# Two transformer layers: latent attention and mLSTM mixer, then routed experts

A Trainium2 kernel in Tile, and a series of changes to it. Each change is traced through the code, then its result is given.

For each of two layers, `run` calls `mixer` and then `moe`, each inside its own SBUF and PSUM pools, while the pools behind `cp`, `wp` and `dp` stay open throughout. `mixer` normalises the token tiles `X`, transposes them into `hh` and `hl`, and interleaves projections, mLSTM and attention as Python generators; its precise products are sums of three matmuls over high and low parts. `ada` computes modulation rows on TensorE, 2048 columns per call, and stores them in the DRAM tiles `ada_d`, from which later lines broadcast rows. `moe` gathers tokens, runs 32 experts in pairs, combines them into `X` and ends with layer-norm statistics that the next layer takes from `nlx`. Waits between engines are generated from recorded accesses, and a tile holds one of its tag's slots from its first write until its last accessor is done.

## The inputs

The reference program's inputs, by name, type and shape:

~~~text
x: float32 [1, 256, 1024]
c: float32 [1, 1024]
ctx: float32 [1, 256, 1024]
c_ctx: float32 [1024]
w_ada: float32 [2, 1024, 6144]
b_ada: float32 [2, 6144]
w_in: float32 [2, 1024, 4272]
b_gates: float32 [2, 16]
w_uq: float32 [2, 384, 768]
w_uk: float32 [2, 256, 512]
w_uv: float32 [2, 256, 512]
g_qn: float32 [2, 384]
g_kvn: float32 [2, 256]
g_mh: float32 [2, 512]
w_bo_mla: float32 [2, 512, 1024]
w_bo_mlstm: float32 [2, 512, 1024]
w_out: float32 [2, 1024, 1024]
ln1_g: float32 [2, 1024]
ln1_b: float32 [2, 1024]
w_rg: float32 [2, 1024, 4]
b_rg: float32 [2, 4]
w_re: float32 [2, 1024, 32]
b_re: float32 [2, 32]
w_e_gate: float32 [2, 32, 1024, 256]
w_e_up: float32 [2, 32, 1024, 256]
w_e_down: float32 [2, 32, 256, 1024]
ln2_g: float32 [2, 1024]
ln2_b: float32 [2, 1024]
~~~

## The kernel

This version passes the check below. Parts that the changes do not touch are left out, as marked.

~~~python
import math
from contextlib import ExitStack
import numpy as np
import concourse.bass as bass
import concourse.tile as tile
from concourse import mybir
F32 = mybir.dt.float32
F32R = mybir.dt.float32r
BF16 = mybir.dt.bfloat16
I32 = mybir.dt.int32
AF = mybir.ActivationFunctionType
OP = mybir.AluOpType
AX = mybir.AxisListType
D = 1024
NCTX = 256
T = 512
NT = 4
L = 2
DIN = 4272
E = 32
EPS = 1e-6
ALPHA = (2 * L) ** 0.25
SCALE = 96 ** -0.5
GUESS = float(0x5F3759DF - 2 ** 22 - 2 ** 31)
BIG = 1e30
NSTAT = 2048
C_ID, C_CAPF, C_CAPB, C_TRI, C_IOTA, C_QTAB, C_CK, C_SK, C_MISC = (
    0, 128, 256, 384, 512, 768, 1280, 1408, 1536)
M_SID, M_SGN, M_I4, M_I32, M_E64, M_T64, M_OB = 0, 1, 33, 37, 69, 101, 108
N_MISC = 128
N_CST = C_MISC + N_MISC
# ... lines 32 to 62 left out
INS = ["x", "c", "ctx", "c_ctx", "w_ada", "b_ada", "w_in", "b_gates", "w_uq", "w_uk", "w_uv", "g_qn", "g_kvn",
       "g_mh", "w_bo_mla", "w_bo_mlstm", "w_out", "ln1_g", "ln1_b", "w_rg", "b_rg", "w_re", "b_re",
       "w_e_gate", "w_e_up", "w_e_down", "ln2_g", "ln2_b"]
NA = 0
# ... lines 67 to 69 left out
IA = 0
GP = 5
class Kern:
    NW = 4
    NU = 40
    NST = 12
    NPM = 4
    UW = 516
# ... lines 78 to 83 left out
    def dump(self, name, ap):
        if name in self.dbg:
            self.nc.gpsimd.dma_start(out=self.dbg[name], in_=ap)
    def u(self, dt=F32, name="u"):
        return self.mp.tile([128, self.UW], dt, tag="u", name=name, bufs=self.NU)[:, 0:512]
    def st(self, dt=F32, name="st"):
        return self.cp.tile([128, 512], dt, tag="st", name=name, bufs=self.NST)
    def pm(self, dt=F32, name="pm"):
        return self.cp.tile([128, 512], dt, tag="pm", name=name, bufs=self.NPM)
    def sm(self, shape, name, dt=F32, bufs=3):
        return self.cur.tile(shape, dt, tag="sm_" + name, name=name, bufs=bufs)
    def ps(self, kind="g", dt=F32):
        return self.pp.tile([128, 512], dt, tag="ps_" + kind, name="ps_" + kind, bufs=self.PSB[kind])
    def w(self, name="w"):
        if self.half is None:
            t = self.wp.tile([128, 2048], F32, tag="W", name=name, bufs=self.NW)
# ... lines 100 to 103 left out
    def wm(self, name="w"):
        self.wi += 1
        i = self.wi % (self.NW + self.NW2 + len(self.spare))
        if i >= self.NW + self.NW2:
            return self.spare[i - self.NW - self.NW2]
        if i >= self.NW:
            return self.w2(name)
        return self.wp.tile([128, 2048], F32, tag="W", name=name, bufs=self.NW)
    def w2(self, name="w2"):
        return self.ep.tile([128, 2048], F32, tag="W2", name=name, bufs=self.NW2)
    def rsqrt(self, out, v, name):
        self.newton(out, v, self.sm(list(v.shape), name + "_ra"))
    def newton(self, out, v, a):
        nc = self.nc
        nc.vector.tensor_scalar(out.bitcast(I32), v.bitcast(I32), -0.5, GUESS, op0=OP.mult, op1=OP.add)
        for _ in range(3):
            if v.shape[1] == 1:
                nc.vector.tensor_scalar(a, out, v, out, op0=OP.mult, op1=OP.mult)
            else:
                nc.vector.tensor_tensor(out=a, in0=out, in1=out, op=OP.mult)
                nc.vector.tensor_tensor(out=a, in0=a, in1=v, op=OP.mult)
            nc.vector.scalar_tensor_tensor(out, a, -1.5, out, op0=OP.add, op1=OP.mult)
    def sub(self, out, a, b):
        self.rr += 1
        eng = self.nc.gpsimd if self.rr % 3 == 0 else self.nc.vector
        eng.tensor_tensor(out=out, in0=a, in1=b, op=OP.subtract)
# ... lines 130 to 135 left out
        def view(t):
            v = t[0:pn]
            if len(src.shape) == 3:
                v = v.rearrange("p (a b) -> p a b", a=src.shape[1])
            return v
# ... lines 141 to 152 left out
    def split_ps(self, src, hi, lo):
        self.nc.scalar.activation(hi, src, AF.Copy)
        self.nc.vector.tensor_tensor(out=lo, in0=src, in1=hi.bitcast(F32), op=OP.subtract)
    def mm3(self, out, terms):
        n = len(terms)
        for i, (ah, al, bh, bl) in enumerate(terms):
            self.nc.tensor.matmul(out, lhsT=ah, rhs=bh, start=(i == 0), stop=False)
            self.nc.tensor.matmul(out, lhsT=ah, rhs=bl, start=False, stop=False)
            self.nc.tensor.matmul(out, lhsT=al, rhs=bh, start=False, stop=(i == n - 1))
    def ln_stats(self, xs, eps=EPS):
        nc = self.nc
        n = len(xs)
# ... lines 165 to 176 left out
    def ln_scale(self, x):
        (mean, r), = self.ln_stats([x])
        nb = self.ss_tile([128, 1], "nb")
        self.nc.vector.scalar_tensor_tensor(nb, mean, -1.0, r, op0=OP.mult, op1=OP.mult)
        return r, nb
    def ss_tile(self, shape, name):
        return self.cp.tile(shape, F32, tag="ln_" + name, name="ln_" + name, bufs=5)
# ... lines 184 to 197 left out
    def router_weights(self, l):
        nc, I = self.nc, self.I
        self.wr = wr = self.cp.tile([128, 8, 36], F32, tag="wr", name="wr", bufs=1)
        self.br = self.cp.tile([128, 36], F32, tag="br", name="br", bufs=1)
# ... lines 202 to 205 left out
        self.lgt = self.cp.tile([128, NT, 36], F32, tag="lgt", name="lgt", bufs=1)
    def logits(self, ts, out):
        nc = self.nc
        for t in ts:
# ... lines 210 to 226 left out
    def halves2(self, x):
        return [x[:, 0:1024], x[:, 1024:2048]]
    def halves(self, x):
        return [x[:, 0:512], x[:, 512:1024]]
    def run(self):
        tc, nc, I = self.tc, self.nc, self.I
        with ExitStack() as ctx:
            self.cp = ctx.enter_context(tc.tile_pool(name="const", bufs=1))
            self.wp = ctx.enter_context(tc.tile_pool(name="wslots", bufs=self.NW))
            self.dp = ctx.enter_context(tc.tile_pool(name="dram", bufs=1, space=bass.MemoryType.DRAM))
            self.cur = self.cp
            self.setup()
            for l in range(L):
                self.l = l
                self.PSB = {"g": 2, "a": 3, "t": 2, "d": 1}
                self.half, self.wi = None, -1
                self.NU = 34 if l == L - 1 else 40
                with tc.tile_pool(name=f"mix{l}", bufs=1, reuse_waits="tile") as self.mp, \
                        tc.tile_pool(name=f"psx{l}", bufs=1, space=bass.MemoryType.PSUM, reuse_waits="tile") as self.pp:
                    self.cur = self.mp
                    self.mixer(l)
                if self.stop == f"mix{l}":
                    return
                self.PSB = {"g": 1, "a": 2, "t": 2, "d": 3}
                self.NW2 = 9 if l == L - 1 else 7
                self.spare = [self.X01] if l == L - 1 else []
                with tc.tile_pool(name=f"moe{l}", bufs=1, reuse_waits="tile") as self.ep, \
                        tc.tile_pool(name=f"psm{l}", bufs=1, space=bass.MemoryType.PSUM, reuse_waits="tile") as self.pp:
                    self.cur = self.ep
                    self.moe(l)
                if self.stop == f"moe{l}":
                    return
    def setup(self):
        nc, I = self.nc, self.I
        cst = self.cst = self.cp.tile([128, N_CST - C_CAPF], F32, name="cst")
        self.X01 = self.cp.tile([128, 2 * D], F32, name="X01")
        self.X = [self.X01[:, t * D:(t + 1) * D] if t < 2 else self.cp.tile([128, D], F32, name=f"X{t}") for t in range(NT)]
        self.cr = self.cp.tile([128, 2, 8], F32, name="cr")
        nc.sync.dma_start(out=self.cr[:, 0], in_=I["c_ctx"].rearrange("(p k) -> p k", k=8))
        nc.sync.dma_start(out=self.cr[:, 1], in_=I["c"].rearrange("o (p k) -> p (o k)", k=8))
        for t in range(NT):
            src = I["ctx"] if t < 2 else I["x"]
            nc.scalar.dma_start(out=self.X[t], in_=src[0, (t % 2) * 128:(t % 2) * 128 + 128, :])
            if t == 0:
                self.ident = self.cp.tile([128, 128], F32, name="ident")
# ... lines 272 to 275 left out
        self.identr = self.cp.tile([64, 64], F32R, name="identr")
        nc.scalar.activation(self.identr, self.ident[0:64, 0:64], AF.Copy)
        self.sT = self.cp.tile([128, 8, 32], F32, name="sT")
        nc.gpsimd.memset(self.sT, 0.0)
        th = self.sm([128, 2, 8], "th")
        nc.scalar.activation(th, self.cr, AF.Tanh, scale=0.5)
        nc.vector.scalar_tensor_tensor(th, th, 1.0, self.cr, op0=OP.add, op1=OP.mult)
        nc.vector.tensor_scalar(self.sT[:, :, 0:2].rearrange("p k r -> p r k"), th, 0.5, None, op0=OP.mult)
        self.h2_d = [self.dp.tile([(NT - 2 * l) * 128, D], F32, name=f"h2d{l}") for l in range(L)]
        self.ada_d = [self.dp.tile([2, 6 * D], F32, name=f"ada{l}") for l in range(L)]
        self.eps = {}
        for e in (EPS, EPS / ALPHA ** 2):
            self.eps[e] = self.cp.tile([128, 1], F32, name=f"eps{len(self.eps)}")
            nc.gpsimd.memset(self.eps[e], e)
        self.zeros = self.cp.tile([128, 1], F32, name="zeros")
        nc.gpsimd.memset(self.zeros, 0.0)
        self.trib = self.cp.tile([128, 128], BF16, name="trib")
        self.onesb = self.cp.tile([128, 128], BF16, name="onesb")
        nc.vector.memset(self.onesb, 1.0)
        self.zr = self.zeros[0:64].to_broadcast([64, 512])
        self.small = []
        for l in range(L):
            bg, gq, gk = (self.cp.tile([128, w], F32, name=f"{nm}{l}") for nm, w in (("bg", 16), ("gq", 3), ("gk", 2)))
            self.bcast(bg, I["b_gates"][l])
            nc.gpsimd.dma_start(out=gq, in_=I["g_qn"][l].rearrange("(k p) -> p k", p=128))
            nc.gpsimd.dma_start(out=gk, in_=I["g_kvn"][l].rearrange("(k p) -> p k", p=128))
            self.small.append((bg, gq, gk))
        self.ss = [self.cp.tile([128, 2, 2, 8], F32, name=f"ss{l}") for l in range(L)]
    def ada(self, l, g, late=False):
        nc, I = self.nc, self.I
        wv = I["w_ada"][l].rearrange("(p k) n -> k p n", k=8)
        ps = self.ps("d")
        def bias():
            bt = self.pm(name="bada") if late else (self.u(name="bada") if first else self.w("bada")[:, 0:512])
            for c in range(4):
                a = g * 2048 + c * 512
                (nc.gpsimd if late else nc.sync).dma_start(out=bt[32 * c:32 * c + 32],
                                                           in_=I["b_ada"][l, a:a + 512].partition_broadcast(32))
            return bt
        first = l == 0 and g == 0
        bt = bias() if first else None
        for kb in range(8):
            if late:
                t = self.wm("wada")
                wt = self.halves2(t)
            else:
                wt = [self.w("wada") for c in range(2)]
            for c in range(2):
                d = nc.sync.dma_start(out=wt[c], in_=wv[kb][:, g * 2048 + c * 1024:g * 2048 + c * 1024 + 1024])
                if late:
                    self.tc.keep_in_program_order(d)
            for c in range(4):
                nc.tensor.matmul(ps[32 * c:32 * c + 32], lhsT=self.sT[:, kb],
                                 rhs=wt[c // 2][:, (c % 2) * 512:(c % 2) * 512 + 512],
                                 start=(kb == 0), stop=(kb == 7))
            if kb < 7:
                yield
        bt = bias() if bt is None else bt
        nc.vector.tensor_tensor(out=bt, in0=ps, in1=bt, op=OP.add)
        if g == 0:
            self.ada_cols(l, bt)
        for r in range(2):
            dst = self.ada_d[l][r:r + 1, g * 2048:g * 2048 + 2048].rearrange("o (c n) -> (o c) n", c=4)
            (nc.gpsimd if l else nc.sync).dma_start(out=dst, in_=bt[r:128:32])
        yield
    def ada_cols(self, l, o):
        nc = self.nc
# ... lines 343 to 350 left out
    def ada_row(self, l, r, w):
        return self.ada_d[l][r, w * D:(w + 1) * D]
    def bcast(self, dst, row):
        self.nc.gpsimd.dma_start(out=dst, in_=row.partition_broadcast(128))
    @staticmethod
    def drain(g):
        for _ in g:
            pass
    @staticmethod
    def chain(*gs):
        for g in gs:
            yield from g
    @staticmethod
    def weave(main, steps, fills):
        done = [0.0] * len(fills)
        for i in range(steps):
            next(main, None)
            for j, (g, n) in enumerate(fills):
                want = n * (i + 1) / steps
                while done[j] < want:
                    done[j] += 1
                    next(g, None)
    def load_cols(self, src, c0, n, extra=None):
        nk = src.shape[0] // 128
        tot = n + (extra[1] if extra else 0)
        kt = 1024 // tot
        kt = 4 if kt >= 4 else kt
        sv = src.rearrange("(k p) n -> p k n", p=128)
        res = []
        for k in range(0, nk, kt):
            v = self.w("wc")[:, 0:kt * tot].rearrange("p (k n) -> p k n", k=kt)
            for o, c, m in [(0, c0, n)] + ([(n, *extra)] if extra else []):
                self.nc.sync.dma_start(out=v[:, :, o:o + m], in_=sv[:, k:k + kt, c:c + m])
            res.append(v)
        return res
    def wsplit(self, vs, cols=None, far=False):
        res = []
        for v in vs:
            if cols is not None:
                v = v[:, :, cols]
            nk, n = v.shape[1:]
            step = 512 // n
            for k in range(0, nk, step):
                m = min(step, nk - k)
                h, lo = self.split_sb(v[:, k:k + m], "ws", not far, far)
                res += [(h[:, i], lo[:, i]) for i in range(m)]
        return res
    def mixer(self, l):
        tc, nc, I = self.tc, self.nc, self.I
        last = l == L - 1
        QT = [2, 3] if last else [0, 1, 2, 3]
        nq = len(QT) * 128
        q0 = QT[0] * 128
        mp = self.mp
        win = I["w_in"][l]
        run = self.drain
        hh = mp.tile([128, 8, 512], F32R, tag="hT", name="hTh", bufs=2)
        hl = mp.tile([128, 8, 512], F32R, tag="hT", name="hTl", bufs=2)
        def tm(v, toks, ws=None):
            ws = ws or self.wsplit(v)
            n = v[0].shape[2]
            for t in toks:
                p = self.ps("g")
                s = slice(t * 128, t * 128 + 128)
                self.mm3(p[:, 0:n], [(hh[:, k, s], hl[:, k, s], ws[k][0], ws[k][1]) for k in range(8)])
                yield t, p
        def start_tiles():
            k2 = [self.u(name="kd") for i in range(2)]
            V1.extend(mp.tile([128, self.UW], F32, tag="u", name="v1", bufs=self.NU).rearrange("p (a b) -> p a b", a=NT)
                      for h in range(4))
            for h in range(4):
                nc.gpsimd.memset(V1[h][:, :, 128:129], 1.0)
            return (self.sm([128, NT, 48], "krg", bufs=1),
                    {t: k2[t // 2][:, (t % 2) * 256:(t % 2) * 256 + 256] for t in range(NT)}, k2)
        def kr_out(t, p):
            nc.scalar.activation(kd[t][:, 128:256], p[:, 0:128], AF.Copy)
            nc.vector.tensor_copy(krg[:, t], p[:, 128:176])
        def mv_out(c, t, p):
            for i in range(2):
                nc.scalar.activation(V1[2 * c + i][:, t, 0:128], p[:, i * 128:i * 128 + 128], AF.Copy)
        V1 = []
        xT = {}
        if l == 0:
            ada0 = self.ada(0, 0)
            next(ada0)
        else:
            vkr = self.load_cols(win, 512, 160, (2208, 96))
            wkr = self.wsplit(vkr)
            krg, kd, kd2 = start_tiles()
            vv = [self.load_cols(win, 1184 + c * 256, 256) for c in range(2)]
            wmv = []
        for t in range(NT):
            r, nb = self.nlx[t] if l else self.ln_scale(self.X[t])
            ts = slice(t * 128, t * 128 + 128)
            for g in range(2):
                xn = (self.u if l else self.st)(name="xn")
                nc.scalar.activation(xn, self.X[t][:, g * 512:g * 512 + 512], AF.Identity, scale=r, bias=nb)
                p = self.ps("t")
                for k in range(4):
                    nc.tensor.transpose(p[:, k * 128:(k + 1) * 128], xn[:, k * 128:(k + 1) * 128], self.ident)
                if l == 0:
                    xT[t, g] = self.u(name="xT")
                    nc.scalar.activation(xT[t, g], p, AF.Copy)
                    continue
                oh, ol = hh[:, 4 * g:4 * g + 4, ts], hl[:, 4 * g:4 * g + 4, ts]
                pv = p.rearrange("p (k c) -> p k c", k=4)
                h = self.pm(name="h").rearrange("p (k c) -> p k c", k=4)
                ss = self.ss[l]
                for k in range(4):
                    k8 = 4 * g + k
                    sc, sh = ss[:, t // 2, 1, k8:k8 + 1], ss[:, t // 2, 0, k8:k8 + 1]
                    if k < 2:
                        nc.scalar.activation(h[:, k], pv[:, k], AF.Identity, scale=sc, bias=sh)
                    else:
                        nc.vector.tensor_scalar(h[:, k], pv[:, k], sc, sh, op0=OP.mult, op1=OP.add)
                nc.scalar.activation(oh, h, AF.Copy)
                self.sub(ol, h, oh.bitcast(F32))
            if l:
                if t == 0:
                    wmv = [self.wsplit(v, None, True) for v in vv]
                kr_out(t, next(tm(vkr, [t], wkr))[1])
                for c in range(2):
                    mv_out(c, t, next(tm(vv[c], [t], wmv[c]))[1])
        if l == 0:
            run(ada0)
            tc.keep_in_program_order(nc.sync.dma_start(out=self.cst, in_=I["cst"][:, C_CAPF:]))
            nc.vector.tensor_copy(self.trib, self.cst[:, C_TRI - C_CAPF:C_TRI - C_CAPF + 128])
            vkr = self.load_cols(win, 512, 160, (2208, 96))
            wkr = self.wsplit(vkr)
            ss = self.ss[l]
            for k in range(8):
                h = self.pm(name="h")
                c = slice(k % 4 * 128, k % 4 * 128 + 128)
                for t in range(NT):
                    s = slice(t * 128, t * 128 + 128)
                    sc, sh = ss[:, t // 2, 1, k:k + 1], ss[:, t // 2, 0, k:k + 1]
                    if t == 3:
                        nc.gpsimd.tensor_scalar(h[:, s], xT[t, k // 4][:, c], sc, sh, op0=OP.mult, op1=OP.add)
                    elif t == 1:
                        nc.scalar.activation(h[:, s], xT[t, k // 4][:, c], AF.Identity, scale=sc, bias=sh)
                    else:
                        nc.vector.tensor_scalar(h[:, s], xT[t, k // 4][:, c], sc, sh, op0=OP.mult, op1=OP.add)
                nc.scalar.activation(hh[:, k], h, AF.Copy)
                self.sub(hl[:, k], h, hh[:, k].bitcast(F32))
                self.dump(f"h{k}", h)
        def cm(v, b, toks0, n):
            ws = self.wsplit(v, slice(b * 128, b * 128 + 128))
            p = self.ps("g")
            s = slice(toks0, toks0 + n)
            self.mm3(p[:, 0:n], [(ws[k][0], ws[k][1], hh[:, k, s], hl[:, k, s]) for k in range(8)])
            return p
        if l == 0:
            krg, kd, kd2 = start_tiles()
            for t, p in tm(vkr, range(NT), wkr):
                kr_out(t, p)
        gen = self.gates(l, krg[:, :, 32:48])
        next(gen)
        mq, mk = [], []
        GN = 2 * l
        for dst, c0, t0, n, sc in ((mk, 928, 0, T, 1.0), (mq, 672, q0, nq, 0.125)):
            v = self.load_cols(win, c0, 256)
            for b in range(2):
                p = cm(v, b, t0, n)
                a = self.u(name="mqk")
                nc.scalar.activation(a[:, 0:n], p[:, 0:n], AF.Copy, scale=sc)
                dst.append(a)
                if (dst is mk, b) == ((True, 1), (False, 0), (False, 1))[GN]:
                    next(gen)
        tpo = [self.u(name="tpo").rearrange("p (a b) -> p a b", a=4) for h in range(4)]
        def mv_cols():
            for c in range(0 if l else 2):
                v = self.load_cols(win, 1184 + c * 256, 256)
                for t, p in tm(v, range(NT)):
                    mv_out(c, t, p)
                    yield
        def po_cols():
            for c in range(2):
                v = self.load_cols(win, 1696 + c * 256, 256)
                for t, p in tm(v, QT):
                    for i in range(2):
                        nc.scalar.activation(tpo[2 * c + i][:, t], p[:, i * 128:i * 128 + 128], AF.Tanh, scale=0.5)
                    yield
        qd = {}
        def kd_cols():
            for t in QT:
                qd[t] = self.u(name="qd")
            v = self.load_cols(win, 256, 256)
            for t, p in tm(v, range(NT)):
                if t in QT:
                    nc.scalar.activation(qd[t][:, 256:384], p[:, 0:128], AF.Copy)
                nc.vector.tensor_copy(kd[t][:, 0:128], p[:, 128:256])
                yield
        def qd_cols():
            v = self.load_cols(win, 0, 256)
            for t, p in tm(v, QT):
                nc.scalar.activation(qd[t][:, 0:256], p[:, 0:256], AF.Copy)
                yield
        def gate_cols(i, tg):
            for b2 in range(4):
                va = self.load_cols(win, (2224, 3248)[i] + b2 * 256, 256)
                for b in range(2):
                    p = cm(va, b, q0, nq)
                    if not last:
                        tg[2 * b2 + b] = self.u(name="tg")
                    elif b == 0:
                        a = self.u(name="tg")
                        tg.update({2 * b2: a[:, 0:256], 2 * b2 + 1: a[:, 256:512]})
                    nc.scalar.activation(tg[2 * b2 + b], p[:, 0:nq], AF.Tanh, scale=0.5)
                    yield
        def gated(i, src, stash, ahead=None):
            tgs = {} if ahead is None else ahead
            cols = gate_cols(i, tgs) if ahead is None else None
            for b2 in range(4):
                vo = self.load_cols(I[("w_bo_mla", "w_bo_mlstm")[i]][l], b2 * 256, 256)
                for b in range(2):
                    if cols:
                        next(cols)
                        yield
                    tg = tgs[2 * b2 + b]
                    ws = self.wsplit(vo, slice(b * 128, b * 128 + 128))
                    p = self.ps("g")
                    self.mm3(p[:, 0:nq], [(ws[k][0], ws[k][1], src[k][0][:, 0:nq], src[k][1][:, 0:nq])
                                          for k in range(4)])
                    nc.vector.scalar_tensor_tensor(tg, tg, 1.0, p[:, 0:nq], op0=OP.add, op1=OP.mult)
                    stash(2 * b2 + b, tg)
                    yield
        yB, yh, yl = {}, {}, {}
        def fin(m, tg):
            nc.gpsimd.tensor_tensor(out=tg, in0=tg, in1=yB[m], op=OP.add)
            yh[m], yl[m] = self.split_sb(tg, "y")
            if l == 0:
                self.dump(f"y{m}", tg)
        fill = mv_cols()
        for _ in range(4):
            next(fill, None)
        gates = next(gen)
        run(fill)
        hmT = [None] * 4
        A = self.mla_setup(l, QT, qd, kd, krg[:, :, 0:32])
        tgB = {} if last else None
        parts = {"p": po_cols, "k": kd_cols, "K": A["kvn"], "v": A["kv"], "q": qd_cols, "Q": A["qnn"], "n": A["qn"],
                 "g": lambda: gate_cols(1, tgB)}
        fill = [parts[x]() for x in ("kKqQpvng" if last else "kKqQpvn")]
        fill = self.chain(*fill)
        fill2 = self.chain(*[self.ada(0, g) for g in (1, 2)]) if l == 0 else self.ada(1, 2)
        mlstm = self.mlstm(l, QT, gates, mq, mk, V1, tpo, hmT)
        self.weave(mlstm, 10, [(fill, 32 if last else 34), (fill2, 8 if last else 16)])
        run(fill)
        run(fill2)
        oT = [None] * 4
        fill = gated(1, hmT, lambda m, tg: yB.__setitem__(m, tg), tgB)
        ada10 = self.ada(1, 0) if l == 0 else iter(())
        att = A["attend"](oT)
        next(att)
        run(mlstm)
        self.weave(att, 7, [(fill, 10 if last else 14), (ada10, NA)])
        run(att)
        run(fill)
        wo = [[], []]
        kinds = sorted(set(t // 2 for t in QT))
        rows = {}
        def load_rows():
            rows["g"] = self.rows_of(I["ln1_g"][l], "lg", self.u)
            rows["b"] = self.rows_of(I["ln1_b"][l], "lb", self.u)
            for r in kinds:
                rows[r] = self.rows_of(self.ada_row(l, r, 2), "g1", self.u)
        LR = 16 - 16 * l
        def out_cols():
            for c in range(4):
                v, = self.load_cols(I["w_out"][l][c * 256:(c + 1) * 256], 0, 512)
                wo[0].extend(self.split_sb(v[:, k], "wo") for k in range(2))
                yield
        fill = out_cols()
        for i, _ in enumerate(gated(0, oT, fin)):
            if i == LR:
                load_rows()
            if i % 2 and i > 8:
                next(fill, None)
        run(fill)
        if LR > 15:
            load_rows()
        lg, lb, g1 = rows["g"], rows["b"], rows
        self.h2 = {}
        self.router_weights(l)
        self.tab = {r: [self.rows_of(self.ada_row(l, r, w), "tab", self.st) for w in (4, 3)] for r in kinds}
        wh = mp.tile([128, 8, 512], F32R, tag="hT", name="woh", bufs=2)
        wl = mp.tile([128, 8, 512], F32R, tag="hT", name="wol", bufs=2)
        for c, v in enumerate(self.load_cols(I["w_out"][l], 512, 512)):
            for k in range(2):
                k8 = 2 * c + k
                nc.scalar.activation(wh[:, k8], v[:, k], AF.Copy)
                self.sub(wl[:, k8], v[:, k], wh[:, k8].bitcast(F32))
                wo[1].append((wh[:, k8], wl[:, k8]))
        for x in [x for r in kinds for x in self.tab[r][0]]:
            nc.vector.tensor_scalar(x, x, 1.0, None, op0=OP.add)
        def project(t, h):
            hs = slice(h * 512, h * 512 + 512)
            s = slice((t - QT[0]) * 128, (t - QT[0]) * 128 + 128)
            X = self.X[t][:, hs]
# ... lines 650 to 652 left out
            nc.vector.scalar_tensor_tensor(a, p, 0.5 / ALPHA, g1[t // 2][h], op0=OP.mult, op1=OP.mult)
            eng = nc.vector if t == QT[-1] and h else nc.gpsimd
            return eng.tensor_tensor(out=X, in0=X, in1=a, op=OP.add)
        def norms(ts):
            for t, (mean, r) in zip(ts, self.ln_stats([self.X[t] for t in ts], EPS / ALPHA ** 2)):
                X2 = self.halves(self.X[t])
                self.affine(X2, X2, mean, r, lg, lb, str(t) in F1)
            for t, (mean, r) in zip(ts, self.ln_stats([self.X[t] for t in ts])):
                tab = self.tab[t // 2]
                self.h2[t] = [self.st(name="h2") for _ in range(2)]
                self.affine(self.h2[t], self.halves(self.X[t]), mean, r, tab[0], tab[1], str(t) in F2)
                for g in range(2):
# ... lines 665 to 721 left out
        def unrev(dst, src, p0, s0, fn):
            for lo, hi in ((0, 256), (256, 512)):
                rv = slice(hi - 1, lo - 1 if lo else None, -1)
                fn(dst[p0:p0 + 32, lo:hi], src[s0:s0 + 32, rv])
# ... lines 726 to 735 left out
        def neg(o, i):
            nc.vector.tensor_scalar(o, i, -1.0, None, op0=OP.mult)
# ... lines 738 to 754 left out
    def mlstm(self, l, QT, gates, mq, mk, V1, tpo, out):
# ... lines 756 to 763 left out
        P = {}
        def weights(h):
# ... lines 766 to 775 left out
            for s in range(NT):
# ... lines 777 to 787 left out
                for d in range(2):
# ... lines 789 to 791 left out
                    def cols(a, e, o):
                        return slice(o + (a - js[0]) * 128, o + (e - js[0]) * 128)
                    def runs(ts):
                        r = []
                        for t in ts:
# ... lines 797 to 835 left out
        def finish(h, hm):
            if l == 0:
                self.dump(f"hm{h}", hm)
            v, r = self.sm([128, nqt], "hv"), self.sm([128, nqt], "hr")
            nc.vector.tensor_scalar(v, mean[:, h, q0:4, 1], EPS, 0.5, op0=OP.add, op1=OP.mult)
            self.rsqrt(r, v, "hrs")
            nc.vector.tensor_scalar(r, r, 0.5, None, op0=OP.mult)
            g = gm[:, h * 128:(h + 1) * 128]
            p = self.ps("t")
            for i, t in enumerate(QT):
                nc.vector.scalar_tensor_tensor(tpo[h][:, t], tpo[h][:, t], 1.0, g, op0=OP.add, op1=OP.mult)
                nc.vector.tensor_scalar(hm[:, t], hm[:, t], mean[:, h, t, 0:1], r[:, i:i + 1], op0=OP.subtract, op1=OP.mult)
            nc.gpsimd.tensor_tensor(out=hm[:, q0:4], in0=hm[:, q0:4], in1=tpo[h][:, q0:4], op=OP.mult)
            for i, t in enumerate(QT):
                nc.tensor.transpose(p[:, i * 128:(i + 1) * 128], hm[:, t], self.ident)
            hi, lo = self.pair(nq, "hmT")
            self.split_ps(p[:, 0:nq], hi, lo)
            out[h] = (hi, lo)
# ... lines 854 to 864 left out
    def mla_setup(self, l, QT, qd, kd, kr):
# ... lines 866 to 871 left out
        S = {}
        def normed(src, ts, n, name):
            ms, rr = sm([128, len(ts)], name, bufs=1), sm([128, len(ts)], name + "r", bufs=1)
            for i, t in enumerate(ts):
# ... lines 876 to 889 left out
        def kv_norm():
            normed(kd, list(range(NT)), 256, "kms")
            yield
        def qn_norm():
            normed(qd, QT, 384, "qms")
            yield
# ... lines 896 to 939 left out
        def qn_part():
            S["qn"] = []
            for k in range(3):
                S["qn"].append(tposed(qd, k, QT, gq[:, k:k + 1]))
                yield
# ... lines 945 to 965 left out
        PT = {}
        def soft(h):
            for grp in ([0, 1], [2], [3]):
# ... lines 969 to 981 left out
                P = self.u(name="P")
# ... lines 983 to 1038 left out
    def route(self, l, QT):
# ... lines 1040 to 1042 left out
        V = nc.vector
        def tt(name, a, b, op, sh=None, dt=F32):
            o = sm(sh or list(a.shape), name, dt, bufs=1)
            V.tensor_tensor(out=o, in0=a, in1=b, op=op)
            return o
        def red(name, a, op):
            o = sm(list(a.shape[:-1]), name, bufs=1)
            V.tensor_reduce(out=o, in_=a, axis=AX.X, op=op)
            return o
        def row(off, w):
            return misc[:, off:off + w][:, None, :].to_broadcast([128, n, w])
        def col(a, w):
            return a[:, :, None].to_broadcast([128, n, w])
        def first(name, eq, tab, w, o, m):
            V.tensor_reduce(out=m, in_=tt(name + "c", eq, row(tab, w), OP.mult), axis=AX.X, op=OP.min)
            V.tensor_tensor(out=o, in0=row(tab, w), in1=col(m, w), op=OP.is_equal)
# ... lines 1059 to 1122 left out
    def route_rows(self, l, q, cum, n):
        nc, sm, misc, V = self.nc, self.sm, self.misc, self.nc.vector
        rows = self.ep.tile([128, 4, n * 128], F32, tag="rows", name="rows", bufs=1)
# ... lines 1126 to 1144 left out
    def moe(self, l):
        tc, nc, I, sm, ep = self.tc, self.nc, self.I, self.sm, self.ep
        last = l == L - 1
        QT = [2, 3] if last else [0, 1, 2, 3]
        n = len(QT)
        N = n * 128
# ... lines 1151 to 1153 left out
        for r in kinds:
            g2[r] = self.rows_of(self.ada_row(l, r, 5), "g2",
                                 lambda name: ep.tile([128, 512], F32, tag="g2", name=name, bufs=n))
# ... lines 1157 to 1187 left out
        def load_indexed(ob, new=None):
            def part(dst, i, o):
                nc.gpsimd.indirect_dma_start(out=dst, out_offset=None, in_=we[i],
                                             in_offset=bass.IndirectOffsetOnAxis(ap=idx[:, ob:ob + 1], axis=0),
                                             element_offset=o)
            W, Wd = {}, {}
            if new is None:
                for k in range(8):
                    wt = self.st(name="wx")
                    for i in range(2):
                        part(wt[:, i * 256:i * 256 + 256], i, k * 256)
                    W[0, k] = wt.rearrange("p (g n) -> p g n", g=2)
                for c in range(2):
                    for h in range(2):
                        Wd[0, c, h] = self.st(name="wx")
                        part(Wd[0, c, h], 2, c * 1024 + h * 512)
                return W, Wd
            for c in range(2):
                wt = new("wx")
                for i in range(2):
                    part(wt[:, i * 1024:i * 1024 + 1024], i, c * 1024)
                wv = wt.rearrange("p (g k n) -> p g k n", g=2, k=4)
                for k in range(4):
                    W[0, 4 * c + k] = wv[:, :, k]
            wt = new("wx")
            for c in range(2):
                part(wt[:, c * 1024:c * 1024 + 1024], 2, c * 1024)
                for h in range(2):
                    Wd[0, c, h] = wt[:, c * 1024 + h * 512:c * 1024 + h * 512 + 512]
            return W, Wd
        iot = ep.tile([128, N], F32, name="iot")
# ... lines 1219 to 1221 left out
        xrs = [ep.tile([128, D], F32, tag=f"xr{i}", name="xr", bufs=1) for i in range(3)]
# ... lines 1223 to 1235 left out
        def turn(x, m):
            xs = ep.tile([128, 8, 128], F32, tag="xs", name="xs", bufs=2)
# ... lines 1238 to 1245 left out
        def place(s0):
            Pm = ep.tile([128, N], F32R, tag="pmr", name="pmr", bufs=3)
# ... lines 1248 to 1251 left out
        def who(s0, sfx=""):
            o = []
            for nm, by in (("tk", lambda c: iot[:, 0:N]), ("ws", lambda c: rows[:, 2 + c, 0:N])):
                v = sm([128, 3], nm + sfx, bufs=1 if sfx else 4)
                for c in range(2):
                    b_ = self.pm(name="pb")
                    nc.vector.scalar_tensor_tensor(b_[:, 0:N], rows[:, c, 0:N], float(s0), by(c),
                                                   op0=OP.is_equal, op1=OP.mult, accum_out=v[:, c:c + 1])
                nc.vector.tensor_tensor(out=v[:, 2:3], in0=v[:, 0:1], in1=v[:, 1:2], op=OP.add)
                o.append(v[:, 2:3])
            return o
# ... lines 1263 to 1273 left out
        def hidden(si, ne):
# ... lines 1275 to 1278 left out
            hT_ = sm([128, 2, 128], "hidT", bufs=2)
            nc.scalar.activation(hT_[:, :, 0:m], t[:, 0:256].rearrange("p (c s) -> p c s", c=2)[:, :, 0:m], AF.Copy)
            return hT_
        def down(hT_, W, ne):
            m = 64 * ne
            yh, yl = ([self.st(F32R, nm) for h in range(2)] for nm in ("yh", "yl"))
            for h in range(2):
                p = self.ps("a")
# ... lines 1287 to 1293 left out
        def combine(parts, sums=None):
            for i, t in enumerate(QT):
                for h in range(2):
                    hs = slice(h * 512, h * 512 + 512)
                    p = self.ps("d")
                    for j, (Pm, yh, yl, m) in enumerate(parts):
                        lt = Pm[0:m, i * 128:i * 128 + 128]
                        nc.tensor.matmul(p, lhsT=lt, rhs=yh[h][0:m], start=(j == 0), stop=False)
                        nc.tensor.matmul(p, lhsT=lt, rhs=yl[h][0:m], start=False, stop=(j == len(parts) - 1))
                    a = self.pm(name="acc") if sums else ep.tile([128, 512], F32, tag="acc", name="acc", bufs=2)
                    nc.vector.tensor_tensor(out=a, in0=p, in1=g2[t // 2][h], op=OP.mult)
                    X = self.X[t][:, hs]
                    if sums:
                        nc.vector.scalar_tensor_tensor(X, a, 1.0, X, op0=OP.mult, op1=OP.add,
                                                       accum_out=sums[t][:, h:h + 1])
                    else:
                        nc.gpsimd.tensor_tensor(out=X, in0=X, in1=a, op=OP.add)
                    yield
        def stats(X, nm, eps):
            v, a, r = (self.ss_tile([128, 2], x) for x in "var")
            q, v, a, r0, r = v[:, 1:2], v[:, 0:1], a[:, 0:1], r[:, 0:1], r[:, 1:2]
            junk = self.cp.tile([128, 1024], BF16, tag="st", name="junk", bufs=self.NST)
            nc.scalar.activation(junk, X, AF.Square, bias=nm, accum_out=q)
            nc.scalar.activation(r0, q, AF.Sqrt, scale=1.0 / D, bias=self.eps[eps])
            nc.vector.tensor_scalar(v, q, -0.5 / D, -0.5 * eps, op0=OP.mult, op1=OP.add)
            nc.vector.reciprocal(r0, r0)
            nc.vector.tensor_scalar(a, r0, v, r0, op0=OP.mult, op1=OP.mult)
            nc.vector.scalar_tensor_tensor(r, a, 1.5, r0, op0=OP.add, op1=OP.mult)
            return r
        def extra(ob, new=None):
            W, Wd = load_indexed(ob, new)
            tok, ws = who(NSTAT + 64 * ob, "" if new else "x")
            xs = turn(gather(tok, 64, None if new else xrs[2]), 64)
            yh, yl = down(hidden(up(xs, W, 1, ws), 1), Wd, 1)
            self.drain(combine([(place(NSTAT + 64 * ob), yh, yl, 64)]))
        done = []
        hid = None
        comb = iter(())
        def finish(hid):
            hT_, j = hid
            Pm = place(128 * j)
            yh, yl = down(hT_, load_down([2 * j, 2 * j + 1], j == E // 2 - 1), 2)
            done.append((Pm, yh, yl, 128))
        rows, idx, cnt = self.route_rows(l, q, cum, n)
        def fetch(j):
            tok, ws = who(128 * j)
            return ws, gather(tok, 128)
        got = {0: fetch(0)}
        eng = mybir.EngineType
        nov = nc.values_load(cnt[0:1, 0:1], engines=(eng.PE, eng.Activation, eng.DVE, eng.Pool), min_val=0, max_val=16)
        o0, om = (0, 8) if last else (1, 16)
        def more(ob):
            with tc.If(nov > ob):
# ... lines 1347 to 1351 left out
        with tc.manual_schedule(engines={eng.PE}):
            xs = turn(got[0][1], 128)
            for j in range(E // 2):
                W = load([2 * j, 2 * j + 1])
# ... lines 1356 to 1361 left out
                if j + 1 < E // 2:
                    xs = turn(got[j + 1][1], 128)
                if len(done) == 2 or last and done and j == E // 2 - 1:
                    self.drain(comb)
                    comb = combine(done)
                    done = []
                for _ in range(n):
                    next(comb, None)
                hid = hidden(si, 2), j
                if j == 3:
                    self.drain(comb)
                    if not last:
                        extra(0, self.wm)
        finish(hid)
        warm = self.ss_tile([128, 1], "nb")
        nc.scalar.activation(warm, self.eps[EPS], AF.Sqrt)
        ln2 = self.wm("ln2")
        for i, nm in enumerate(("ln2_g", "ln2_b")):
            nc.sync.dma_start(out=ln2[:, i * D:i * D + D], in_=I[nm][l].partition_broadcast(128))
        lg, lb = ln2[:, 0:D], ln2[:, D:2 * D]
        self.drain(comb)
        sums = {t: sm([128, 3], "sum", bufs=n) for t in QT}
        comb = combine(done, sums)
        for t in QT:
            for h in range(2):
                next(comb)
            X = self.X[t]
            nm, s2 = self.ss_tile([128, 4], "mv")[:, 0:1], sums[t][:, 2:3]
            nc.vector.tensor_scalar(nm, sums[t][:, 0:1], sums[t][:, 1:2], -1.0 / D, op0=OP.add, op1=OP.mult)
            r = stats(X, nm, EPS / ALPHA ** 2)
            nc.vector.scalar_tensor_tensor(X, X, nm, lg, op0=OP.add, op1=OP.mult)
            if last:
                for h in range(2):
                    hs = slice(h * 512, h * 512 + 512)
                    nc.vector.scalar_tensor_tensor(X[:, hs], X[:, hs], r, lb[:, hs], op0=OP.mult, op1=OP.add)
                    nc.sync.dma_start(out=self.out[0, (t - 2) * 128:(t - 1) * 128, hs], in_=X[:, hs])
                continue
            nc.vector.scalar_tensor_tensor(X, X, r, lb, op0=OP.mult, op1=OP.add, accum_out=s2)
            self.dump(f"x2_{l}_{t}", X)
            nm, nb = self.ss_tile([128, 4], "mv")[:, 0:1], self.ss_tile([128, 1], "nb")
            nc.vector.tensor_scalar(nm, s2, -1.0 / D, None, op0=OP.mult)
            r = stats(X, nm, EPS)
            nc.vector.tensor_tensor(out=nb, in0=nm, in1=r, op=OP.mult)
            self.nlx[t] = (r, nb)
        if not last:
            self.drain(self.ada(1, 1, True))
            self.half = None
def kernel(**inputs):
    import concourse.bacc as bacc
    from concourse.bass_utils import run_bass_kernel_spmd as _run
    nc = bacc.Bacc("TRN2", target_bir_lowering=False, num_devices=1)
# ... lines 1413 to 1415 left out
    for n, a in allin.items():
        arrays[f"in_{n}"] = a
        I[n] = nc.dram_tensor(f"in_{n}", a.shape, mybir.dt.from_np(a.dtype), kind="ExternalInput").ap()
    out = nc.dram_tensor("out_0", (1, 256, D), F32, kind="ExternalOutput").ap()
    with tile.TileContext(nc, schedule_with_timeline_sim=True) as tc:
        Kern(tc, I, out).run()
    r = _run(nc, [arrays], core_ids=[0])
    return r.results[0]["out_0"]
~~~

## The check

Each version is built for the chip and then run in the instruction-level simulator with its race detector on. The run must end, and the outputs must be finite and agree with the reference within bounds. A version can fail by a data race (a PSUM bank conflict among them), a semaphore race, a deadlock, NaN or inf, wrong values, a read of memory that it has not written, or a refusal by the build. The simulator fills memory that was never written with NaN and refuses most reads of bytes that still belong to an earlier tile. Tile gives a tile its slot at its first write; tiles of one tag take their slots in the order in which the code first writes them, while other ready work may be reordered; a deadlock over slots is found when the kernel is built.

## Change 1, to the kernel above

~~~diff
--- before.py
+++ after.py
@@ -435,15 +435,13 @@
             next(ada0)
         else:
             vkr = self.load_cols(win, 512, 160, (2208, 96))
-            wkr = self.wsplit(vkr)
             krg, kd, kd2 = start_tiles()
             vv = [self.load_cols(win, 1184 + c * 256, 256) for c in range(2)]
-            wmv = []
-        for t in range(NT):
+        def start(t):
             r, nb = self.nlx[t] if l else self.ln_scale(self.X[t])
             ts = slice(t * 128, t * 128 + 128)
             for g in range(2):
-                xn = (self.u if l else self.st)(name="xn")
+                xn = self.st(name="xn")
                 nc.scalar.activation(xn, self.X[t][:, g * 512:g * 512 + 512], AF.Identity, scale=r, bias=nb)
                 p = self.ps("t")
                 for k in range(4):
@@ -465,12 +463,31 @@
                         nc.vector.tensor_scalar(h[:, k], pv[:, k], sc, sh, op0=OP.mult, op1=OP.add)
                 nc.scalar.activation(oh, h, AF.Copy)
                 self.sub(ol, h, oh.bitcast(F32))
-            if l:
-                if t == 0:
-                    wmv = [self.wsplit(v, None, True) for v in vv]
-                kr_out(t, next(tm(vkr, [t], wkr))[1])
-                for c in range(2):
-                    mv_out(c, t, next(tm(vv[c], [t], wmv[c]))[1])
+        def from_start(t):
+            kr_out(t, next(tm(vkr, [t], wkr))[1])
+            for c in range(2):
+                mv_out(c, t, next(tm(vv[c], [t], wmv[c]))[1])
+        if l == 0:
+            for t in range(NT):
+                start(t)
+        else:
+            def norm(*ts):
+                for t in ts:
+                    next(self.norms[t])
+            norm(0)
+            wkr = self.wsplit(vkr)
+            start(0)
+            norm(2, 1)
+            wmv = [self.wsplit(v, None, True) for v in vv]
+            start(1)
+            from_start(0)
+            norm(3, 2)
+            start(2)
+            from_start(1)
+            norm(3)
+            start(3)
+            from_start(2)
+            from_start(3)
         if l == 0:
             run(ada0)
             tc.keep_in_program_order(nc.sync.dma_start(out=self.cst, in_=I["cst"][:, C_CAPF:]))
@@ -1373,21 +1390,20 @@
                     if not last:
                         extra(0, self.wm)
         finish(hid)
-        warm = self.ss_tile([128, 1], "nb")
-        nc.scalar.activation(warm, self.eps[EPS], AF.Sqrt)
-        ln2 = self.wm("ln2")
+        ln2 = self.wp.tile([128, 2048], F32, tag="W", name="ln2", bufs=self.NW)
         for i, nm in enumerate(("ln2_g", "ln2_b")):
             nc.sync.dma_start(out=ln2[:, i * D:i * D + D], in_=I[nm][l].partition_broadcast(128))
         lg, lb = ln2[:, 0:D], ln2[:, D:2 * D]
         self.drain(comb)
-        sums = {t: sm([128, 3], "sum", bufs=n) for t in QT}
+        sums = {t: self.ss_tile([128, 2, 6], "st")[:, 0] for t in QT}
         comb = combine(done, sums)
-        for t in QT:
+        def norm(t):
             for h in range(2):
                 next(comb)
             X = self.X[t]
             nm, s2 = self.ss_tile([128, 4], "mv")[:, 0:1], sums[t][:, 2:3]
             nc.vector.tensor_scalar(nm, sums[t][:, 0:1], sums[t][:, 1:2], -1.0 / D, op0=OP.add, op1=OP.mult)
+            yield
             r = stats(X, nm, EPS / ALPHA ** 2)
             nc.vector.scalar_tensor_tensor(X, X, nm, lg, op0=OP.add, op1=OP.mult)
             if last:
@@ -1395,14 +1411,20 @@
                     hs = slice(h * 512, h * 512 + 512)
                     nc.vector.scalar_tensor_tensor(X[:, hs], X[:, hs], r, lb[:, hs], op0=OP.mult, op1=OP.add)
                     nc.sync.dma_start(out=self.out[0, (t - 2) * 128:(t - 1) * 128, hs], in_=X[:, hs])
-                continue
+                yield
+                return
             nc.vector.scalar_tensor_tensor(X, X, r, lb, op0=OP.mult, op1=OP.add, accum_out=s2)
             self.dump(f"x2_{l}_{t}", X)
             nm, nb = self.ss_tile([128, 4], "mv")[:, 0:1], self.ss_tile([128, 1], "nb")
             nc.vector.tensor_scalar(nm, s2, -1.0 / D, None, op0=OP.mult)
+            yield
             r = stats(X, nm, EPS)
             nc.vector.tensor_tensor(out=nb, in0=nm, in1=r, op=OP.mult)
             self.nlx[t] = (r, nb)
+            yield
+        self.norms = {t: norm(t) for t in QT}
+        for t in (2, 2, 3, 3) if last else (0, 1, 0, 2, 1, 3):
+            next(self.norms[t])
         if not last:
             self.drain(self.ada(1, 1, True))
             self.half = None
~~~

The change turns the closing normalisation of `moe` into generators in `self.norms`, resumed inside the next layer's `mixer`, with `sums` moved to `ss_tile`, `ln2` to tag `W` and `xn` to `st`. Two things are to be checked: whether `ln2` can hold its `W` slot until the last resumed step while `vkr` and `vv` load, and whether the `ln_` statistics stay within five slots per tag until read.

The last readers of `lg` and `lb` stand in the second step of `norm(t)`. `moe` issues `(0, 1, 0, 2, 1, 3)`, which leaves second steps for tokens 2 and 3; `norm(2, 1)` and `norm(3, 2)` run them. `ln2` lies in `wp`, open across both layers, and takes one of `NW = 4` slots. `vkr` and `vv` are six pieces of 1024 columns, and the next `load_cols` comes after `from_start(3)`. The two second steps need `X`, `sums` and `junk`; the `wsplit` calls read only loaded pieces. Neither waits for a later `W` tile, so `ln2` is released without a circle.

`sums` takes four `ln_st` tiles. `mv` is written for tokens 0, 1, 0, 2, 1, 3, 2, 3, and a token's first `nm` ends in the step that writes its second, so at most four are live. `nb` is written in third steps, four in all. `v` and `a` end inside `stats`. Each kept `r` is read by `start(t)`, which follows that token's third step, so two at most are live. Five slots suffice for every tag.

Verdict: it passes the check.

Result: the version passed the check.

## Change 2, on top of change 1

~~~diff
--- before.py
+++ after.py
@@ -533,12 +533,17 @@
                 dst.append(a)
                 if (dst is mk, b) == ((True, 1), (False, 0), (False, 1))[GN]:
                     next(gen)
+        V1 = [mp.tile([128, self.UW], F32, tag="u", name="v1", bufs=self.NU).rearrange("p (a b) -> p a b", a=NT)
+              for h in range(4)]
         tpo = [self.u(name="tpo").rearrange("p (a b) -> p a b", a=4) for h in range(4)]
+        for h in range(4):
+            nc.gpsimd.memset(V1[h][:, :, 128:129], 1.0)
         def mv_cols():
-            for c in range(0 if l else 2):
+            for c in range(2):
                 v = self.load_cols(win, 1184 + c * 256, 256)
                 for t, p in tm(v, range(NT)):
-                    mv_out(c, t, p)
+                    for i in range(2):
+                        nc.scalar.activation(V1[2 * c + i][:, t, 0:128], p[:, i * 128:i * 128 + 128], AF.Copy)
                     yield
         def po_cols():
             for c in range(2):
@@ -599,7 +604,7 @@
                 self.dump(f"y{m}", tg)
         fill = mv_cols()
         for _ in range(4):
-            next(fill, None)
+            next(fill)
         gates = next(gen)
         run(fill)
         hmT = [None] * 4
~~~

The change allocates `V1` anew after the `mq` and `mk` projections, sets its ones column there, and lets `mv_cols` fill it in both layers. Two things are to be checked: whether the `V1` that `mlstm` receives is fully written in each layer, and whether the `NU` slots of tag `u` suffice with the `v1` tiles of `start_tiles` allocated as well.

A `v1` tile has `UW` = 516 columns, four tokens of 129. The `memset` writes column 128 of every token. `mv_cols` now runs `c` over 2, `t` over 4 and `i` over 2: sixteen activations of 128 columns, one per head and token. It yields eight times in either layer, so four plain `next(fill)` calls succeed and `run(fill)` takes the other four. Its matmuls read `hh` and `hl`, complete for all tokens by then, and the next `hT` tile, `woh`, is written far below. `self.mlstm(...)` is called after the drain with the rebound `V1`, so every column it receives is written.

The four tiles from `start_tiles` lose their name at the rebinding and have no reader. In layer 0 their only access is a `memset`; in layer 1 the last is `mv_out` inside `from_start(3)`. Both stand above the new tiles' first write, the new `memset`. The old four release their slots on earlier instructions alone, so `v1` needs four of the 40 or 34 `u` slots at a time, as in the version it starts from.

Verdict: it passes the check.

Result: the version passed the check.

## Change 3, to the kernel above

~~~diff
--- before.py
+++ after.py
@@ -499,10 +499,12 @@
             s = slice(toks0, toks0 + n)
             self.mm3(p[:, 0:n], [(ws[k][0], ws[k][1], hh[:, k, s], hl[:, k, s]) for k in range(8)])
             return p
-        if l == 0:
-            krg, kd, kd2 = start_tiles()
-            for t, p in tm(vkr, range(NT), wkr):
-                kr_out(t, p)
+        krg = self.sm([128, NT, 48], "krg", bufs=1)
+        kd2 = [self.u(name="kd") for i in range(2)]
+        kd = {t: kd2[t // 2][:, (t % 2) * 256:(t % 2) * 256 + 256] for t in range(NT)}
+        for t, p in tm(vkr, range(NT), wkr):
+            nc.scalar.activation(kd[t][:, 128:256], p[:, 0:128], AF.Copy)
+            nc.vector.tensor_copy(krg[:, t], p[:, 128:176])
         gen = self.gates(l, krg[:, :, 32:48])
         next(gen)
         mq, mk = [], []
@@ -516,12 +518,17 @@
                 dst.append(a)
                 if (dst is mk, b) == ((True, 1), (False, 0), (False, 1))[GN]:
                     next(gen)
+        V1 = [mp.tile([128, self.UW], F32, tag="u", name="v1", bufs=self.NU).rearrange("p (a b) -> p a b", a=NT)
+              for h in range(4)]
         tpo = [self.u(name="tpo").rearrange("p (a b) -> p a b", a=4) for h in range(4)]
+        for h in range(4):
+            nc.gpsimd.memset(V1[h][:, :, 128:129], 1.0)
         def mv_cols():
-            for c in range(0 if l else 2):
+            for c in range(2):
                 v = self.load_cols(win, 1184 + c * 256, 256)
                 for t, p in tm(v, range(NT)):
-                    mv_out(c, t, p)
+                    for i in range(2):
+                        nc.scalar.activation(V1[2 * c + i][:, t, 0:128], p[:, i * 128:i * 128 + 128], AF.Copy)
                     yield
         def po_cols():
             for c in range(2):
~~~

The change allocates and fills `krg`, `kd` and `V1` after the start loop in both layers, while layer 1 still calls `start_tiles` and writes its own set first. Two things are to be checked: whether the second `krg` can take the single `sm_krg` slot after the first, and whether the `wkr` pieces still hold their data when `tm` reads them again in layer 1.

In layer 1 the first `krg` comes from `start_tiles`, and `kr_out` writes it for tokens 0 to 3 inside the start loop. Then the name `krg` is bound to a second tile of tag `sm_krg`, with `bufs=1`. `gates` and `mla_setup` are called below and receive the second, so the first tile's last access is the `kr_out` write of token 3. The second takes its slot at its own first `tensor_copy`, later in the code. Its wait depends on earlier work only, so one slot serves both. In layer 0 `start_tiles` is no longer called, and one `krg` exists.

`wkr` is made once, from two views of `[128, 4, 256]`; `wsplit` cuts each into two-row pieces. A tile's release depends on all its accessors, including the second `tm(vkr, range(NT), wkr)`, so the pieces keep their data through those matmuls. `tm` takes only `v[0].shape[2]` from `vkr`, so no `W` slot is kept. Before the second pass writes its `kd`, the old `kd`, old `v1` and `wmv` pieces have had their last access, so keeping `wkr` longer closes no circle.

Verdict: it passes the check.

Result: the version passed the check.

## Change 4, to the kernel above

~~~diff
--- before.py
+++ after.py
@@ -285,7 +285,7 @@
         self.ada_d = [self.dp.tile([2, 6 * D], F32, name=f"ada{l}") for l in range(L)]
         self.eps = {}
         for e in (EPS, EPS / ALPHA ** 2):
-            self.eps[e] = self.cp.tile([128, 1], F32, name=f"eps{len(self.eps)}")
+            self.eps[e] = self.cp.tile([128, 1], F32, name="eps")
             nc.gpsimd.memset(self.eps[e], e)
         self.zeros = self.cp.tile([128, 1], F32, name="zeros")
         nc.gpsimd.memset(self.zeros, 0.0)
~~~

The change gives both epsilon tiles of `setup` the one name `eps` in place of `eps0` and `eps1`. Two things are to be checked: whether the two tiles, allocated from `cp` with `bufs=1`, can both be live after the second `memset`, and whether each `self.eps[e]` holds its own value at every later use, such as the `AF.Sqrt` bias in `stats`.

The loop in `setup` runs for `EPS` and `EPS / ALPHA ** 2`; `ALPHA ** 2` is 2, so there are two keys and two tiles. Neither call gives `tag=`, so the name is the tag, and both now share tag `eps` of pool `const` with one slot. The first `memset` takes that slot. The second `memset` needs it and must wait until the first tile's last reader is done.

One reader that must be done first is `stats(X, nm, EPS)` in layer 0's `moe`, whose `AF.Sqrt` has `bias=self.eps[eps]`. Its input `X` was scaled by the `r` of `stats(X, nm, EPS / ALPHA ** 2)`, whose `AF.Sqrt` reads the second tile. The second tile has no value before its `memset`. So the `memset` waits for the slot, the slot for the later `stats`, that for the earlier `stats`, and that for the `memset`: two tiles, one slot. The slot of `ln2` stays held too, since its half `lb` is read behind the stalled step.

Mixed-up values never arise: the dictionary holds two separate tiles, and the build cannot place the second.

Verdict: it deadlocks.

Result: the version deadlocked.

~~~text
DeadlockException: Deadlock detected!
Tile eps_90 (needed by I-91, InstMemset from kernel.py::289) is waiting for a slot of tag 'eps' (without tag= or offset=, a tile's tag is its name) of pool 'const' (bufs=1); all of that tag's slots are held by eps_88.
Tile wc_10566 (needed by I-10567, InstDMACopy from kernel.py::383) is waiting for a slot of tag 'W' of pool 'wslots' (bufs=4); all of that tag's slots are held by ln2_9778, wc_10036, wc_10068, wc_10071.
If the tiles on a line above must be live at the same time, raise bufs= for their tag or give some of them another tag.
  line 1420, in kernel: with tile.TileContext(nc, schedule_with_timeline_sim=True) as tc:
~~~
